# A change to a kernel

A Trainium2 kernel in raw Bass. Each change is traced through the code before it is run; then its result is given, and at the end why.

## The inputs

From the reference program:

~~~python
D_MODEL = 1024
BATCH = 1
SEQ = 512
DEPTH = 2
N_MIXERS = 4
D_FF = 2816
NORM_EPS = 1e-6
N_SUBLAYERS = 3
N_ADA = 3 * N_SUBLAYERS
POOL_WINDOWS = (2, 4, 8, 16)
POOL_GROUP = D_MODEL // len(POOL_WINDOWS)
POOL_MAX_W = max(POOL_WINDOWS)
FOX_HEADS = 16
FOX_HEAD_DIM = D_MODEL // FOX_HEADS
FOX_BLOCK = 128
S5_GROUP = 16
S5_GROUPS = D_MODEL // S5_GROUP
S5_STATE = 64
S5_DT_MIN = 1e-3
S5_DT_MAX = 1e-1
CONV_WIDTH = 3
LAYERS_PER_MIXER = tuple(len(range(m, DEPTH, N_MIXERS)) for m in range(N_MIXERS))
HEAD_DIM = 64
A_HEADS = 8
B_HEADS = 4
DILATED_CONFIGS = ((128, 1), (512, 4), (2048, 16))
MAX_WINDOW = 2048
Q_BLOCK = 128
A_WIDTH = A_HEADS * HEAD_DIM
B_QK_WIDTH = B_HEADS * 2 * HEAD_DIM
B_V_WIDTH = B_HEADS * 2 * HEAD_DIM
ATTN_IN = 3 * A_WIDTH + 2 * B_QK_WIDTH + B_V_WIDTH
ATTN_OUT = A_WIDTH + B_V_WIDTH
ATTN_SPLITS = (A_WIDTH, 2 * A_WIDTH, 3 * A_WIDTH, 3 * A_WIDTH + B_QK_WIDTH, 3 * A_WIDTH + 2 * B_QK_WIDTH)
LRU_WIDTH = D_MODEL
LRU_BLOCKS = 8
def setup_inputs(seed=0):
    out = dict(first_inputs(seed))
    for name, value in second_inputs(seed + 1).items():
        if name != "x":
            out[name + "_2"] = value
    return out
def setup_inputs(seed=0):
    import zlib
    import numpy as np
    out = dict(_drawn_inputs(seed))
    spreads = {}
    factors = {'norm_g': 3.893,
     'pool_scale': 3.228,
     'fox_q_gain': 8.0,
     'fox_k_gain': 8.0,
     'attn_norm_2': 3.626,
     'a_q_norm_2': 32.708,
     'a_k_norm_2': 40.372,
     'b_q_norm_2': 7.292,
     'b_k_norm_2': 7.352,
     'b_sub_norm_2': 157.857,
     'b_lam_q1_2': 32.448,
     'b_lam_k1_2': 200.0,
     'rec_norm_2': 20.439,
     'rec_conv_b_2': 13.783,
     'rec_gate_a_b_2': 58.646,
     'rec_gate_x_b_2': 57.278,
     'ffn_norm_2': 18.45,
     'ffn_conv_b_2': 31.924}
    for name, (base, spread) in spreads.items():
        noise = np.random.default_rng([zlib.crc32(name.encode()), seed]).standard_normal(out[name].shape)
        drawn = base * np.exp(spread * noise) if base else spread * noise
        out[name] = __import__('jax').numpy.asarray(drawn.astype(out[name].dtype))
    for name, factor in factors.items():
        out[name] = (out[name] * factor).astype(out[name].dtype)
    return out
~~~

## The kernel

This version passes the check below. Parts that the changes do not touch are left out, as marked.

~~~python
from contextlib import ExitStack, nullcontext
import numpy as np
import concourse.bass as bass
from concourse import mybir
F32, F32R, BF16, I32 = mybir.dt.float32, mybir.dt.float32r, mybir.dt.bfloat16, mybir.dt.int32
ALU = mybir.AluOpType
ACT = mybir.ActivationFunctionType
S, D, KT = 512, 1024, 8
DFF, FFN2 = 2816, 3072
NSUB = 6
ADA = 3 * D
EPS = 1e-6
RING = 4
# ... lines 14 to 16 left out
SEG = [0, 128, 384, 768, 1280]
# ... lines 18 to 20 left out
KT_AT = (0, 4, 7, 9)
# ... lines 22 to 24 left out
TURN_BANK = 5
# ... lines 26 to 28 left out
SUM_SLOT = 3
HALF = S // 2
STAT = 256
# ... lines 32 to 60 left out
def h_parts(nm):
    m = nm["m"]
    return [(k, h) for h in range(2) for k in range(m)] + [(k, None) for k in range(m, KT)]
def make_plan(upto=None):
# ... lines 65 to 73 left out
    seq += [("norm", dict(s=None, gain="attn_norm", gcol=0)), ("attproj", dict(fox=False)),
# ... lines 75 to 78 left out
            ("norm", dict(s=None, gain="ffn_norm", gcol=KT)),
            ("ffn", dict(gate=None, conv=1, halves=[(6, 12), (6, 12)]))]
    if upto is not None:
        seq = seq[:upto]
    seq.append(("finish", {}))
    at = dict(c=0, g=0, n=0, x=0, e=0, cv=0, q=0, a=0, o=0, sq=0, sa=0, h=0, ht=0, td=0)
    plan = []
    for i, (kind, f) in enumerate(seq):
        normed = i + 1 < len(seq) and seq[i + 1][0] == "norm"
        full = FULL_TILES[kind] if normed else 4
        st = dict(f, kind=kind, full=full, **at)
        plan.append(st)
        add = dict.fromkeys(at, 0)
        if kind == "start":
            add.update(g=2, x=6)
        elif kind == "norm":
# ... lines 95 to 101 stand in the diff
                add["g"] += ng + 2
                add["e"] += ng
                add["x"] += 6
                if f["conv"] is not None:
                    add["cv"] += ng
            if full < 4:
                add["x"] += 4 - full
                add["td"] = tail_signals(nt, full)[2]
        elif kind == "poolmix":
            add.update(c=2, g=4, x=10)
        elif kind == "attproj":
            add.update(c=24 + f["fox"], g=6, q=4)
        elif kind == "attend":
            add.update(g=1, a=HEADS, o=KT - 1)
        elif kind == "project":
            add.update(c=8, g=2, x=9, td=tail_signals(8, full)[2])
# ... lines 118 to 123 left out
    for st, after in zip(plan, plan[1:] + [None]):
# ... lines 125 to 128 left out
def build(nc, A, out, upto=None):
    plan, NCH = make_plan(upto)
    ctx = ExitStack()
    with ctx:
        def sb(name, shape, dt=F32, at=None):
            return (at or ctx).enter_context(nc.sbuf_tensor(name, shape, dt))
        def sem(name):
            return ctx.enter_context(nc.semaphore(name))
        raw = sb("raw", [128, RING, 1024])
        wh = sb("wh", [128, RING, 1024], F32R)
        wl = sb("wl", [128, RING, 1024], F32R)
        X = sb("X", [128, KT, S])
        HH = sb("HH", [128, KT, S], F32R)
        HL = sb("HL", [128, KT, S], F32R)
# ... lines 143 to 151 left out
        with ExitStack() as temps:
            WK = sb("WK", [128, 4, S], F32, temps)
            SG = sb("SG", [128, 2, S], F32, temps)
            PR = sb("PR", [128, 2, S], F32, temps)
            HT = sb("HT", [128, 2, S], F32, temps)
            bands = sb("bands", [128, 1280], F32, temps)
        PTS = sb("PTS", [128, 20, 128])
# ... lines 159 to 179 left out
        QB = arena[:, 0:4096].rearrange("p (k t) -> p k t", k=KT)
        KB = arena[:, 4096:8192].rearrange("p (k t) -> p k t", k=KT)
        VB = arena[:, 8192:12288].rearrange("p (k c) -> p k c", k=4)
# ... lines 183 to 187 left out
        SP_ = accf[:, 0:5120].rearrange("p (s c) -> p s c", s=4)
# ... lines 189 to 192 left out
        ZT = arena[:, 0:4096].rearrange("p (a c) -> p a c", a=4)
# ... lines 194 to 210 left out
        PS = [ctx.enter_context(nc.psum_tensor(f"PS{i}", [128, 4, 512], F32)) for i in range(2)]
# ... lines 212 to 223 left out
        raw_full = [sem(f"raw_full{r}") for r in range(RING)]
        ada0_in = [sem(f"ada0_in{i}") for i in range(8)]
        ada_in = [sem(f"ada_in{i}") for i in range(ADA_RING)]
        bias_in = [sem(f"bias_in{i}") for i in range(4)]
        hi_done, lo_done, chunk_used, bank_free = (sem(n) for n in (
            "hi_done", "lo_done", "chunk_used", "bank_free"))
        par_in, x_in, bands_in, const_done = (sem(n) for n in (
            "par_in", "x_in", "bands_in", "const_done"))
        cond_done, ada0_step, ada_step = (sem(n) for n in ("cond_done", "ada0_step", "ada_step"))
# ... lines 233 to 240 stand in the diff
            "gate_act", "act_hi", "a_ready", "conv_base", "tap_done", "prod"))
        qk_square, qk_stat, qk_var, qk_root, qk_done, v_half = (sem(n) for n in (
            "qk_square", "qk_stat", "qk_var", "qk_root", "qk_done", "v_half"))
        qk_hi, qk_lo, f_read = (sem(n) for n in ("qk_hi", "qk_lo", "f_read"))
        f_neg, f_exp, f_log, cum_done, cum_out = (sem(n) for n in (
            "f_neg", "f_exp", "f_log", "cum_done", "cum_out"))
        score_done, s_ready, p_ready, tr_done, pt_act, pt_vec = (sem(n) for n in (
            "score_done", "s_ready", "p_ready", "tr_done", "pt_act", "pt_vec"))
        pv_done, pv_read, sub_normed, o_turned, o_hi, o_ready = (sem(n) for n in (
            "pv_done", "pv_read", "sub_normed", "o_turned", "o_hi", "o_ready"))
        bias_masked, rz_ready, combined, sub_summed, rz_spread, rz_copied = (sem(n) for n in (
            "bias_masked", "rz_ready", "combined", "sub_summed", "rz_spread", "rz_copied"))
        pool_step, sub_root = (sem(n) for n in ("pool_step", "sub_root"))
        lam_dot, lam_exp, sp_neg, sp_exp = (sem(n) for n in (
            "lam_dot", "lam_exp", "sp_neg", "sp_exp"))
        mixed, mixed_all, pooled = (sem(n) for n in ("mixed", "mixed_all", "pooled"))
        rc_base, rc_tap, rc_conv, rc_hi, rc_ready = (sem(n) for n in (
            "rc_base", "rc_tap", "rc_conv", "rc_hi", "rc_ready"))
        gate_used, gates_done, tanh_done, exp_done, t_read, root_done = (sem(n) for n in (
            "gate_used", "gates_done", "tanh_done", "exp_done", "t_read", "root_done"))
        ix_done, y_done, gelu_ready, y_prod, y_hi = (sem(n) for n in (
            "ix_done", "y_done", "gelu_ready", "y_prod", "y_hi"))
        out_rows, out_vec, out_act, out_done = (sem(n) for n in (
# ... lines 264 to 266 left out
        def norm_at(nm, h):
            return 2 * nm["n"] + h if nm["n"] else 1
        def part_of(tile, h):
            return tile[:, cols(h)] if h is not None else tile.rearrange("p (h t) -> p h t", h=2)
        def root_bank(ps, h):
            return ps[:, 2 + h, 0:HALF] if h is not None else ps[:, 2:4, 0:HALF]
# ... lines 273 to 283 left out
        def _(sp):
# ... lines 285 to 309 left out
            rows = out[0].rearrange("(a p) c -> p a c", p=128)
# ... lines 311 to 385 left out
        def _(act):
            at = dict(split=0)
            F = nc.scalar.activation
            def split(c, dc=0):
# ... lines 390 to 393 left out
                F(wh[:, r, :], raw[:, r, :], ACT.Copy).then_inc(hi_done, 1)
            def split_until(n):
                while at["split"] < min(n, NCH):
                    split(at["split"])
                    at["split"] += 1
# ... lines 399 to 403 left out
            F(identb[:, :], ident[:, :], ACT.Copy).then_inc(const_done, 1)
            F(maskb[:, :], maskf[:, :], ACT.Copy).then_inc(const_done, 1)
            F(bonesr[:, :], bones[:, :], ACT.Copy).then_inc(const_done, 1)
# ... lines 407 to 410 left out
            def square(nm, k, h=None):
                i = x_parts(nm).index((k, h))
                if k == 3 or (k == 7 and h != 0):
                    act.wait_ge(bank_free, nm["g"] - 1 + k // 4)
                else:
                    act.wait_ge(x_ready, x_count(nm, i))
                if i >= 4:
                    act.wait_ge(sq_added, nm["sa"] + i - 3)
                slot = (i - 1) % 3 if i >= 1 and k else SUM_SLOT
                F(WK[:, slot, cols(h)], X[:, k, cols(h)], ACT.Square).then_inc(sq_ready, 1)
            def seed(nm, h):
                act.wait_ge(mean_ready, norm_at(nm, h))
                a = slice(2 * h, 2 * h + 2) if nm["n"] else slice(0, 4)
# ... lines 424 to 430 stand in the diff
                src = HT[:, j % 2, cols(h)]
                if nm["s"] is not None:
                    F(HH[:, k, cols(h)], src, ACT.Identity, bias=mod[:, nm["s"], k:k + 1]).then_inc(hh_done, 1)
                else:
                    F(HH[:, k, cols(h)], src, ACT.Copy).then_inc(hh_done, 1)
            def norm_head(nm):
                halved = range(4 + nm["full"], KT)
# ... lines 438 to 481 left out
            def hidden_group(st, e, g, c_end, cv, j, dt, it):
                act.wait_ge(chunk_used, c_end + it * 8)
                if st["conv"] is None:
                    F(SG[:, :, :], PS[g % 2][:, 0:2, :], ACT.Silu).then_inc(gate_act, 1)
                else:
                    for t in range(4):
                        col = COL["ffnconv"] + ((st["conv"] * 12 + j) * 4 + t) * 4
                        if isinstance(it, int):
                            w2, b = par[:, col + 2:col + 3], par[:, col + 3:col + 4]
                        else:
                            w2 = par[:, bass.ds(it * 32 + (col + 2), 1)]
                            b = par[:, bass.ds(it * 32 + (col + 3), 1)]
                        F(WK[:, t, :], PS[g % 2][:, t, :], ACT.Identity, bias=b, scale=w2).then_inc(conv_base, 1)
                    act.wait_ge(bank_free, g + 1 + it * 2)
                    F(SG[:, :, :], WK[:, 0:2, :], ACT.Gelu_apprx_tanh).then_inc(gate_act, 1)
                if st["conv"] is None:
                    act.wait_ge(bank_free, g + 1 + it * 2)
                else:
                    act.wait_ge(prod, cv + 1 + it * 2)
                dst = AH[:, dt:dt + 2, :] if isinstance(dt, int) else AH[:, bass.ds(dt, 2), :]
                F(dst, PR[:, :, :], ACT.Copy).then_inc(act_hi, 1)
            for st in plan:
                kind, c, g = st["kind"], st["c"], st["g"]
                if kind == "norm":
                    m = st["m"]
# ... lines 507 to 515 stand in the diff
                        seed(st, 1)
                        if m == KT:
                            h_hi(st, m - 1)
                        else:
                            split_until(c + 3)
                        for j in range(m, 2 * m):
                            h_hi(st, j)
                        if m < KT:
                            split_until(c + RING)
                        for j in range(2 * m, m + KT):
                            h_hi(st, j)
                elif kind == "ffn":
                    e, cv, j = st["e"], st["cv"], 0
# ... lines 529 to 541 stand in the diff
                            split_until(c + 4 + RING)
                            hidden_group(st, e, g, c + 4, cv, j, 4 * pairs, 0)
                            e, cv, g, c, j = e + 1, cv + 1, g + 1, c + 4, j + 1
                        for half in range(2):
                            if half == 1 and c + nt // 2 == c_last:
                                tilewise_tail(st, c, nt)
                            else:
# ... lines 549 to 551 left out
                elif kind == "poolmix":
                    for part in range(2):
                        act.wait_ge(chunk_used, c + part + 1)
                        F(ZT[:, 0:2, 512 * part:512 * part + 512], PS[(g + part) % 2][:, 0:2, :], ACT.Copy).then_inc(mixed, 1)
# ... lines 556 to 562 left out
                elif kind == "attproj":
                    def square_hi(idx, t):
                        act.wait_ge(qk_square, idx + 1)
                        F(SH[:, t, :], WK[:, t, :], ACT.Copy).then_inc(qk_hi, 1)
                    for i in range(4):
# ... lines 568 to 580 left out
                        for t in range(4):
                            F(dst[:, t, :], PS[g % 2][:, t, :], ACT.Copy).then_inc(act_step, 1)
# ... lines 583 to 588 left out
                        for p in range(2):
                            if p == 0:
                                act.wait_ge(qk_var, q + 1)
                            else:
                                act.wait_ge(bank_free, g + 1)
                            F(PR[:, :, :], SG[:, :, :], ACT.Abs_reciprocal_sqrt).then_inc(qk_root, 1)
# ... lines 595 to 749 left out
        def _(dve):
            at = dict(split=0, step=0, ada=0)
            TT, TS, STT = nc.vector.tensor_tensor, nc.vector.tensor_scalar, nc.vector.scalar_tensor_tensor
# ... lines 753 to 760 left out
            def split_until(n):
                while at["split"] < min(n, NCH):
                    split(at["split"])
                    at["split"] += 1
# ... lines 765 to 804 left out
            def add_out(st, g, c_end, first, gate):
                dve.wait_ge(chunk_used, c_end)
                for t in range(4):
# ... lines 808 to 813 left out
                    ins.then_inc(x_ready if t < 3 else bank_free, 1)
            def ada_sum(tile, s, j):
                return nc.vector.tensor_tensor_reduce(tile, tile, condb, 1.0, 0.0, ALU.mult, ALU.add, mod[:, s, j:j + 1])
            def ada0(k):
                for m in (2 * k, 2 * k + 1):
                    dve.wait_ge(ada0_in[m % 8], 16 * (m // 8 + 1))
                    ada_sum(ADA0[:, m % 8, :], 0, k if m % 2 else 8 + k).then_inc(ada0_step, 1)
            def ada0_done(k, n):
                dve.wait_ge(ada0_step, 2 * (k + n))
                scale = mod[:, 0, 8 + k:8 + k + n]
                link(TT(mod[:, 0, k:k + n], mod[:, 0, k:k + n], P("adab", k, n), ALU.add))
                link(TT(scale, scale, P("adab", 8 + k, n), ALU.add))
                link(STT(scale, scale, 1.0, P("ng", k, n), ALU.add, ALU.mult))
# ... lines 827 to 836 left out
            def add_square(nm, k, h=None):
                i = x_parts(nm).index((k, h))
                dve.wait_ge(sq_ready, nm["sq"] + i + 1)
                if i > 1:
                    dve.wait_ge(sq_added, nm["sa"] + i - 1)
                total = WK[:, SUM_SLOT, cols(h)]
                TT(total, total, WK[:, (i - 1) % 3, cols(h)], ALU.add).then_inc(sq_added, 1)
            def norm_mean(nm, h):
                if nm["n"]:
                    dve.wait_ge(sq_used, norm_at(nm, h) - 1)
# ... lines 847 to 851 left out
            def norm_root(nm, h):
                a = slice(2 * h, 2 * h + 2) if nm["n"] else slice(0, 4)
                v, y, t_ = st4[:, 0, a], st4[:, 1, a], st4[:, 2, a]
                dve.wait_ge(seed_ready, norm_at(nm, h))
                link(TT(t_, v, y, ALU.mult))
                link(STT(t_, t_, -0.5, y, ALU.mult, ALU.mult))
                STT(y, t_, 1.5, y, ALU.add, ALU.mult).then_inc(root_ready, 1)
            def h_scale(nm, j):
                (k, h), s = h_parts(nm)[j], nm["s"]
                gain = mod[:, s, 8 + k:9 + k] if s is not None else P(nm["gain"], nm["gcol"] + k)
                if j in (0, nm["m"]):
# ... lines 863 to 870 stand in the diff
                ht, hh, hl = HT[:, j % 2, cols(h)], HH[:, k, cols(h)].bitcast(F32), HL[:, k, cols(h)]
                if s is not None:
                    STT(hl, ht, mod[:, s, k:k + 1], hh, ALU.add, ALU.subtract).then_inc(h_ready, 1)
                else:
                    TT(hl, ht, hh, ALU.subtract).then_inc(h_ready, 1)
            def norm_head(nm, add_x):
                halved = range(4 + nm["full"], KT)
# ... lines 878 to 982 left out
            def pair_sums(pair, i, fox):
# ... lines 984 to 992 left out
                for qt in (3, 2, 1, 0):
                    first, second = (SP_[:, slot + u, SEG[qt]:SEG[qt + 1]] for u in range(2))
                    STT(first, second, rz[:, slot + 1, qt:qt + 1], first, ALU.mult, ALU.add).then_inc(combined, 1)
            def hidden_group(st, e, g, cv, j, dt, it):
                dve.wait_ge(a_ready, e + 1 + it * 2)
                if st["conv"] is None:
                    dve.wait_ge(gate_act, e + 1 + it * 2)
                    TT(PR[:, :, :], SG[:, :, :], PS[g % 2][:, 2:4, :], ALU.mult).then_inc(bank_free, 1)
                else:
                    for tap in (1, 0):
                        sh = 2 - tap
                        for t in range(4):
                            col = COL["ffnconv"] + ((st["conv"] * 12 + j) * 4 + t) * 4 + tap
                            w = par[:, col:col + 1] if isinstance(it, int) else par[:, bass.ds(it * 32 + col, 1)]
                            dve.wait_ge(conv_base if tap else tap_done, 4 * cv + t + 1 + it * 8)
                            y = WK[:, t, sh:S]
                            ins = STT(y, PS[g % 2][:, t, 0:S - sh], w, y, ALU.mult, ALU.add)
                            if tap:
                                ins.then_inc(tap_done, 1)
                            elif t == 3:
                                ins.then_inc(bank_free, 1)
                    dve.wait_ge(gate_act, e + 1 + it * 2)
                    TT(PR[:, :, :], SG[:, :, :], WK[:, 2:4, :], ALU.mult).then_inc(prod, 1)
                dve.wait_ge(act_hi, e + 1 + it * 2)
                dst, hi = ((AL[:, dt:dt + 2, :], AH[:, dt:dt + 2, :]) if isinstance(dt, int) else
                           (AL[:, bass.ds(dt, 2), :], AH[:, bass.ds(dt, 2), :]))
                TT(dst, PR[:, :, :], hi.bitcast(F32), ALU.subtract).then_inc(a_ready, 1)
            for st in plan:
                kind, c, g = st["kind"], st["c"], st["g"]
                if kind == "start":
                    dve.wait_ge(cond_done, 1)
                    for k in range(4):
                        ada0(k)
                    ada0_done(0, 4)
                elif kind == "norm":
                    m = st["m"]
# ... lines 1029 to 1053 stand in the diff
                        if m == KT:
                            h_scale(st, 4)
                            h_scale(st, 5)
                            h_lo(st, 4)
                        norm_mean(st, 1)
                        if m == KT:
                            h_scale(st, 6)
                            h_lo(st, 5)
                        norm_root(st, 1)
                        if m == KT:
                            h_scale(st, 7)
                            h_lo(st, 6)
                            h_lo(st, 7)
                        h_scale(st, m)
                        for j in range(m + 1, m + KT):
                            h_scale(st, j)
# ... lines 1070 to 1075 left out
                elif kind == "ffn":
                    e, cv, j = st["e"], st["cv"], 0
# ... lines 1078 to 1080 left out
                    for ng, nt in st["halves"]:
                        if ada:
                            for u in range(ng):
# ... lines 1084 to 1087 left out
                                e, cv, g, c, j = e + 1, cv + 1, g + 1, c + 4, j + 1
                            ada_until(min(ada, at["ada"] + 1))
                        pairs = 0 if ada else ng // 2
# ... lines 1091 to 1097 left out
                        e, cv, g, c, j = e + 2 * pairs, cv + 2 * pairs, g + 2 * pairs, c + 8 * pairs, j + 2 * pairs
                        if ng % 2 and not ada:
                            split_until(c + 4 + RING)
                            hidden_group(st, e, g, cv, j, 4 * pairs, 0)
                            e, cv, g, c, j = e + 1, cv + 1, g + 1, c + 4, j + 1
# ... lines 1103 to 1239 left out
                elif kind == "rec":
# ... lines 1241 to 1257 left out
                    g0 = g
# ... lines 1259 to 1329 left out
        def _(pe):
            MM = nc.tensor.matmul
            def unit(c, half, g, operands, first, last, dc=0, swap=False, lo_after=None, signal=None, after_halves=False):
                r = c % RING
                if half == 0:
                    pe.wait_ge(lo_done, dc + (c + 1))
                def weights(part, j):
                    return part[:, r, 512 * half + 128 * j:512 * half + 128 * j + 128]
                if lo_after:
                    for j in range(4):
                        MM(PS[g % 2][:, j, :], weights(wh, j), operands(j)[0], start=first, stop=False)
                        MM(PS[g % 2][:, j, :], weights(wl, j), operands(j)[0], start=False, stop=False)
                    pe.wait_ge(*lo_after)
                    for j in range(4):
                        mm = MM(PS[g % 2][:, j, :], weights(wh, j), operands(j)[1], start=False, stop=last)
                else:
                    for j in range(4):
                        xh, xl = operands(j)
                        if swap:
                            w = slice(512 * half, 512 * half + 512)
                            trio = ((xh, wh[:, r, w]), (xh, wl[:, r, w]), (xl, wh[:, r, w]))
                        else:
                            trio = ((weights(wh, j), xh), (weights(wh, j), xl), (weights(wl, j), xh))
                        for i, (l, x) in enumerate(trio):
                            mm = MM(PS[g % 2][:, j, :], l, x, start=(first and i == 0), stop=(last and i == 2),
                                    skip_group_check=after_halves)
                if half == 1:
                    mm.then_inc(chunk_used, 1)
                elif signal:
                    mm.then_inc(signal, 1)
            def group(c, g, n, tiles, ready=None, inserts=None, dc=0, dg=0, swap=False, skip_after=99, nm=None):
                m = nm["m"] if nm else 0
                if m:
                    halved_units(c, g, nm, inserts, skip_after)
                elif g >= 2:
                    pe.wait_ge(bank_free, dg + (g - 1))
                for k in range(m, n):
                    lo_after = None
                    for s_, v in (ready(k) if ready else ()):
                        if k == 0 and s_ is h_ready and not swap:
                            lo_after = (s_, v)
                            pe.wait_ge(hh_done, v)
                        else:
                            pe.wait_ge(s_, v)
                    unit(c + k // 2 + (k > skip_after), k % 2, g, lambda j: tiles(k, j), k == 0, k == n - 1, dc, swap, lo_after,
# ... lines 1375 to 1380 stand in the diff
                    for k in range(m):
                        cc, at_ = c + k // 2 + (k > skip_after), nm["h"] + h * m + k + 1
                        if k % 2 == 0:
                            pe.wait_ge(lo_done, cc + 1)
                        hh, hl = HH[:, k, cols(h)], HL[:, k, cols(h)]
                        first = h == 0 and k == 0
                        def weights(part, j):
                            o = 512 * (k % 2) + 128 * j
                            return part[:, cc % RING, o:o + 128]
                        pe.wait_ge(hh_done, at_)
                        if first:
                            pe.wait_ge(x_ready, nm["x"])
                            for j in range(4):
                                if j == 3:
                                    pe.wait_ge(bank_free, g - 1)
                                MM(ps[:, j, cols(h)], weights(wh, j), hh, start=True, stop=False, skip_group_check=True)
                                MM(ps[:, j, cols(h)], weights(wl, j), hh, start=False, stop=False, skip_group_check=True)
                        pe.wait_ge(h_ready, at_)
                        for j in range(4):
                            o = ps[:, j, cols(h)]
                            mm = MM(o, weights(wh, j), hl, start=False, stop=False, skip_group_check=True)
                            if not first:
                                MM(o, weights(wh, j), hh, start=False, stop=False, skip_group_check=True)
                                mm = MM(o, weights(wl, j), hh, start=False, stop=False, skip_group_check=True)
# ... lines 1405 to 1408 left out
                        if h == 1 and k % 2 == 1:
                            mm.then_inc(chunk_used, 1)
# ... lines 1411 to 1416 left out
            def square_sums(nm, h):
                ps = PS[nm["g"] % 2]
                pe.wait_ge(sq_added, nm["sa"] + x_parts(nm).index((7, h)))
                for a in (2 * h, 2 * h + 1):
                    mm = MM(ps[:, 2 + h, STAT + a:STAT + a + 1], WK[:, SUM_SLOT, 128 * a:128 * a + 128], ones[:, 0:1],
                            start=True, stop=True, skip_group_check=True)
                mm.then_inc(sq_used, 1)
            def first_sums(nm):
                pe.wait_ge(x_ready, 3)
                for k in range(KT):
                    pe.wait_ge(sq_ready, nm["sq"] + k + 1)
                    slot = (k - 1) % 3 if k else SUM_SLOT
                    for a in range(4):
                        mm = MM(PS[nm["g"] % 2][:, 2, STAT + a:STAT + a + 1], WK[:, slot, 128 * a:128 * a + 128], ones[:, 0:1],
# ... lines 1431 to 1433 left out
            def spread_root(nm, h):
                ps, halves = PS[nm["g"] % 2], (h,) if nm["n"] else (0, 1)
                pe.wait_ge(root_ready, norm_at(nm, h))
                for a in (a for half in halves for a in (2 * half, 2 * half + 1)):
                    o = 128 * (a % 2)
                    mm = MM(ps[:, 2 + a // 2, o:o + 128], st4[:, 1, a:a + 1].broadcast_to((128, 128)), ident[:, :],
                            start=True, stop=True, skip_group_check=True)
                mm.then_inc(rb_ready, 1)
            def turn_back(g, half):
                pe.wait_ge(bank_free, g - 1 + half)
                for a in range(4):
                    for k in range(4):
                        mm = nc.tensor.transpose(PS[(g + half) % 2][:, a, 128 * k:128 * k + 128],
# ... lines 1447 to 1490 left out
            def value_mms(pair, i, fox, g):
                bank, slot, col = attend_bank(6, g), 2 * (pair % 2), 128 * tile_of(fox, i)
                pe.wait_ge(pt_act, before(pair + 1, 2, 2))
                if plain(fox, i):
# ... lines 1495 to 1497 left out
                    for qt in range(4):
                        for u in range(2):
                            mm = MM(attend_bank(7, g)[64 * u:64 * u + 64, 128 * qt:128 * qt + 128],
# ... lines 1501 to 1504 left out
                if plain(fox, i):
                    for kt in range(4):
                        for u in range(2):
                            at_, n = 10 * u + KT_AT[kt], 4 - kt
                            mm = MM(bank[64 * u:64 * u + 64, 128 * kt:512], VB[:, kt, col + 64 * u:col + 64 * u + 64],
                               PTS[:, at_:at_ + n, :].rearrange("p n q -> p (n q)"), start=(kt == 0), stop=(kt == 3),
                               skip_group_check=True)
                else:
                    for qt in range(4):
                        for kt in range(qt + 1):
                            mm = MM(bank[:, 128 * qt:128 * qt + 128], PTS[:, KT_AT[kt] + qt - kt, :], VB[:, kt, col:col + 128],
                                    start=(kt == 0), stop=(kt == qt), skip_group_check=True)
                mm.then_inc(pv_done, 1)
            def transposes(pair, i, fox, g):
# ... lines 1519 to 1524 left out
                for r, (bank, _) in enumerate(t_rounds(fox, i)):
# ... lines 1526 to 1533 left out
                    for m, (u, kt, qt) in enumerate(blocks[4 * r:4 * r + 4]):
                        mm = nc.tensor.transpose(attend_bank(bank, g)[:, 128 * m:128 * m + 128],
                                                 SP_[:, 2 * (pair % 2) + u, SEG[qt] + 128 * kt:SEG[qt] + 128 * kt + 128],
                                                 ident[:, :])
                    mm.then_inc(tr_done, 1)
            def turn_pair(pair, i, fox, g):
# ... lines 1540 to 1542 left out
                for qt in range(4):
                    mm = nc.tensor.transpose(attend_bank(TURN_BANK, g)[:, 128 * qt:128 * qt + 128],
                                             OT[:, pair % 2, qt, :], ident[:, :])
                mm.then_inc(o_turned, 1)
            def h_tile(k, j):
                return HH[:, k, :], HL[:, k, :]
# ... lines 1549 to 1552 left out
            for st in plan:
                kind, c, g, n = st["kind"], st["c"], st["g"], st["n"]
                h_ready_at = lambda k: [(h_ready, st["h"] - KT + k + 1)]
                nm = plan[plan.index(st) - 1] if kind in ("ffn", "attproj", "rec", "poolmix") else None
                if kind == "start":
                    pe.wait_ge(x_in, 16)
                    for k in range(KT):
                        for a in range(4):
                            mm = nc.tensor.transpose(PS[k // 4][:, k % 4, 128 * a:128 * a + 128],
                                                     XIN[:, a, 128 * k:128 * k + 128], ident[:, :])
                        mm.then_inc(xt_done, 1)
                elif kind == "norm":
                    if st["m"] == 0:
                        first_sums(st)
                        pe.wait_ge(bank_free, g)
                        spread_root(st, 0)
                        keep_busy(g, 5)
                elif kind == "ffn":
                    e = st["e"]
                    c_last = c + sum(4 * ng + nt for ng, nt in st["halves"])
# ... lines 1573 to 1580 stand in the diff
                                group(c + 4 * u, g + u, KT, h_tile, dc=it * 8, dg=it * 2)
                        c, g, e2 = c + 8 * pairs, g + 2 * pairs, e2 + 2 * pairs
                        if ng % 2:
                            group(c, g, KT, h_tile)
                            c, g, e2 = c + 4, g + 1, e2 + 1
                        for half in range(2):
                            if half == 1 and c + nt // 2 == c_last:
                                tilewise(st, c, g, nt, lambda j, k: (AH[:, k, :], AL[:, k, :]))
                            else:
                                group(c, g, nt, a_tile, (lambda k: [(a_ready, e + k // 2 + 2)]))
                            c, g = c + nt // 2, g + 1
                        e = e2
                elif kind == "poolmix":
                    for h in range(2):
                        for part in range(2):
# ... lines 1596 to 1598 left out
                            else:
                                pe.wait_ge(bank_free, g + part - 1)
                            r, ps = (c + part) % RING, PS[(g + part) % 2]
                            for kk in range(4):
                                k, w = 4 * part + kk, slice(256 * kk, 256 * kk + 256)
                                pe.wait_ge(h_ready, nm["h"] + KT * h + k + 1)
                                for a in (2 * h, 2 * h + 1):
                                    o, t = ps[:, a, 256 * (kk // 2):256 * (kk // 2) + 256], slice(128 * a, 128 * a + 128)
                                    for i, (l, x) in enumerate(((HH[:, k, t], wh[:, r, w]), (HH[:, k, t], wl[:, r, w]),
                                                                (HL[:, k, t], wh[:, r, w]))):
                                        mm = MM(o, l, x, start=(kk == 0 and i == 0), stop=(kk == 3 and i == 2),
                                                skip_group_check=True)
# ... lines 1611 to 1614 left out
                            if h == 1:
                                mm.then_inc(chunk_used, 1)
                    nm = st["next"]
                    pe.wait_ge(bands_in, 16)
                    def pool(d, h=None):
                        half, j, o = d // 4, d % 4, d // 2 * 2 * BAND
                        for b in {None: (0, 1, 2, 3), 0: (0, 1), 1: (1, 2, 3)}[h]:
# ... lines 1622 to 1624 left out
                            mm = MM(PS[(g + 2 + half) % 2][:, j, 128 * b + lo:128 * b + hi], ZT[:, b, 128 * d:128 * d + 128],
                                    bands[:, w + lo:w + hi], start=(b == (1 if h else 0)),
                                    stop=(b == (1 if h == 0 else 3)), skip_group_check=True)
                        mm.then_inc(pooled, 1)
# ... lines 1629 to 1641 left out
                elif kind == "attproj":
# ... lines 1643 to 1650 left out
                    def forget(c=c, g=g):
# ... lines 1652 to 1655 left out
                        for k in range(KT):
                            w = slice(128 * k, 128 * k + 128)
                            for i, (l, x) in enumerate(((wh[:, r, w], HH[:, k, :]), (wh[:, r, w], HL[:, k, :]),
                                                        (wl[:, r, w], HH[:, k, :]))):
                                mm = MM(PS[(g + 1) % 2][:, 0, :], l, x, start=(k == 0 and i == 0), stop=(k == KT - 1 and i == 2))
                        mm.then_inc(chunk_used, 1)
                    inserts = None
                    for i in range(6):
                        ready = h_ready_at if i == 0 else None
# ... lines 1665 to 1685 left out
                elif kind == "attend":
                    p0, fox = st["a"] // 2, st["fox"]
                    for i in range(PAIRS + 2):
# ... lines 1689 to 1696 left out
                        if i == 1:
                            pe.wait_ge(bank_free, g)
# ... lines 1699 to 1702 left out
                elif kind == "project":
                    if st["src"] == "attend":
# ... lines 1705 to 1708 left out
                        def ready(k):
                            if k == KT - 1:
                                return [(bank_free, ga + 1)]
                            return [(o_ready, st["o"] - (KT - 1) + max(k + 1, KT - 2))]
                    else:
                        order = range(KT)
                        def ready(k):
                            return [(o_ready, st["o"] - KT + k + 1)]
                    group(c, g, KT, lambda k, j: h_tile(order[k], j), ready)
                    tilewise(st, c + 4, g + 1, KT, lambda j, k: (HH[:, k, :], HL[:, k, :]))
                elif kind == "rec":
                    group(c, g, KT, h_tile, h_ready_at, nm=nm)
                    tilewise(st, c + 4, g + 1, KT, lambda j, k: (HH[:, k, :], HL[:, k, :]))
                    ca, cb, g0 = c + 8, c + 13, g
                    def gates(c, i, half, t, read):
                        def go():
                            pe.wait_ge(bank_free, g0 + 2 + read)
# ... lines 1726 to 1733 left out
def _pack(inp):
    f = {k: np.asarray(v) for k, v in inp.items()}
    units = []
    def rows(w, k):
        return w[128 * k:128 * k + 128]
    def dense(w, cols, order=None):
        for c in cols:
            for k in order or range(w.shape[0] // 128):
                units.append(rows(w, k)[:, c:c + 512])
    def tilewise(w, c):
        nk = w.shape[0] // 128
        blocks = [rows(w, k)[:, c + 128 * j:c + 128 * j + 128] for j in range(4) for k in range(nk)]
        for i in range(0, len(blocks), 4):
            units.append(np.concatenate(blocks[i:i + 4], 1))
# ... lines 1748 to 1761 stand in the diff
                tilewise(part, 512)
            else:
                dense(part, (512,))
# ... lines 1765 to 1771 stand in the diff
    ffn(wi[0, 1], wo[0, 1], h1)
    ffn(wi[1, 0], wo[1, 0], h1)
    forget = np.zeros((128, KT, 128), np.float32)
    forget[:, :, :HEADS] = fx[:, 3 * D:].reshape(KT, 128, HEADS).transpose(1, 0, 2)
    dense(fx, (0,))
    units[-2:-2] = [forget.reshape(128, 1024)[:, :512], forget.reshape(128, 1024)[:, 512:]]
    dense(fx, range(512, 3 * D, 512))
    project(f["fox_w_o"][0])
    ffn(wi[1, 1], wo[1, 1], h1)
    dense(f["attn_w_in_2"][0], (0, 512, 1536, 2048, 1024, 2560))
    project(f["attn_w_out_2"][0], SECOND)
    ffn(f["ffn_w_up_2"][0], f["ffn_w_down_2"][0], h2)
# ... lines 1784 to 1864 left out
~~~

## The check

Each version is built for the chip and then run in the instruction-level simulator with its race detector on. The run must end, and the outputs must be finite and agree with the reference within bounds. A version can fail by a data race, a semaphore race, a deadlock, NaN or inf, wrong values, a read of memory that it has not written, or a refusal by the build. The simulator fills memory that was never written with NaN and refuses most reads of bytes that still belong to an earlier tile.

## Change 1, to the kernel above

~~~diff
--- before.py
+++ after.py
@@ -95,7 +95,7 @@
             st["full"] = plan[-2]["full"]
             st["m"] = 0 if st["s"] == 0 else 8 if seq[i + 1][0] == "poolmix" else 4
             n_x, n_h = len(x_parts(st)), len(h_parts(st))
-            add.update(g=1, n=1, sq=n_x, sa=n_x - 1, h=n_h, ht=n_h - 1)
+            add.update(g=1, n=1, sq=n_x, sa=n_x - 1, h=n_h, ht=n_h - (st["m"] > 0))
         elif kind == "ffn":
             for ng, nt in f["halves"]:
                 add["c"] += 4 * ng + nt
@@ -233,8 +233,8 @@
         xt_done, x_ready, sq_ready, sq_added, sq_used, mean_ready = (sem(n) for n in (
             "xt_done", "x_ready", "sq_ready", "sq_added", "sq_used", "mean_ready"))
         tile_done = sem("tile_done")
-        seed_ready, root_ready, rb_ready = (sem(n) for n in (
-            "seed_ready", "root_ready", "rb_ready"))
+        seed_ready, root_ready, rb_ready, rb_copied = (sem(n) for n in (
+            "seed_ready", "root_ready", "rb_ready", "rb_copied"))
         ht_done, hh_done, h_ready, vec_step, act_step = (sem(n) for n in (
             "ht_done", "hh_done", "h_ready", "vec_step", "act_step"))
         gate_act, act_hi, a_ready, conv_base, tap_done, prod = (sem(n) for n in (
@@ -424,7 +424,7 @@
                 F(st4[:, 1, a], st4[:, 0, a], ACT.Abs_reciprocal_sqrt).then_inc(seed_ready, 1)
             def h_hi(nm, j):
                 k, h = h_parts(nm)[j]
-                if j < len(h_parts(nm)) - 1:
+                if j < len(h_parts(nm)) - 1 or not nm["m"]:
                     act.wait_ge(ht_done, nm["ht"] + j + 1)
                 else:
                     act.wait_ge(bank_free, nm["g"] + 1)
@@ -507,9 +507,21 @@
                     if m == 0:
                         split_until(1)
                         seed(st, 0)
-                        split_until(c + RING)
-                        for j in range(KT):
-                            h_hi(st, j)
+                        split_until(2)
+                        act.wait_ge(rb_ready, norm_at(st, 0))
+                        F(part_of(PR[:, 1, :], None), root_bank(PS[g % 2], None), ACT.Copy).then_inc(rb_copied, 1)
+                        h_hi(st, 0)
+                        split_until(3)
+                        h_hi(st, 1)
+                        h_hi(st, 2)
+                        split_until(4)
+                        h_hi(st, 3)
+                        h_hi(st, 4)
+                        split_until(5)
+                        h_hi(st, 5)
+                        split_until(6)
+                        h_hi(st, 6)
+                        h_hi(st, 7)
                     else:
                         for j in range(4, m - 1):
                             h_hi(st, j)
@@ -529,13 +541,20 @@
                     c_last = c + sum(4 * ng + nt for ng, nt in st["halves"])
                     for ng, nt in st["halves"]:
                         pairs = ng // 2
+                        if e == 0:
+                            split_until(c + 4 + RING)
+                            hidden_group(st, 0, g, c + 6, cv, 0, 0, 0)
+                            split_until(c + 8 + RING)
+                            hidden_group(st, 1, g + 1, c + 8, cv, 1, 2, 0)
+                            e, g, c, j, pairs = 2, g + 2, c + 8, 2, pairs - 1
+                        dt = 2 * j if e == 2 else 0
                         with act.Fori(0, pairs) as it:
                             for u in range(2):
                                 base = at["split"]
                                 for cc in range(base + 4 * u, base + 4 * u + 4):
                                     split(cc, it * 8)
                                 hidden_group(st, e + u, g + u, c + 4 * (u + 1), cv + u, j + u,
-                                             it * 4 + 2 * u, it)
+                                             it * 4 + (dt + 2 * u), it)
                         at["split"] += 8 * pairs
                         e, cv, g, c, j = e + 2 * pairs, cv + 2 * pairs, g + 2 * pairs, c + 8 * pairs, j + 2 * pairs
                         if ng % 2:
@@ -863,8 +882,9 @@
                     dve.wait_ge(rb_ready, norm_at(nm, h or 0))
                 if j >= 2:
                     dve.wait_ge(h_ready, nm["h"] + j - 1)
-                STT(part_of(HT[:, j % 2, :], h), part_of(X[:, k, :], h), gain, root_bank(PS[nm["g"] % 2], h),
-                    ALU.mult, ALU.mult).then_inc(ht_done if j < len(h_parts(nm)) - 1 else bank_free, 1)
+                root = root_bank(PS[nm["g"] % 2], h) if nm["m"] or j == 0 else part_of(PR[:, 1, :], None)
+                STT(part_of(HT[:, j % 2, :], h), part_of(X[:, k, :], h), gain, root,
+                    ALU.mult, ALU.mult).then_inc(ht_done if j < len(h_parts(nm)) - 1 or not nm["m"] else bank_free, 1)
             def h_lo(nm, j):
                 (k, h), s = h_parts(nm)[j], nm["s"]
                 dve.wait_ge(hh_done, nm["h"] + j + 1)
@@ -1029,25 +1049,26 @@
                     if m == 0:
                         norm_mean(st, 0)
                         norm_root(st, 0)
-                        for k in range(KT):
+                        h_scale(st, 0)
+                        split_until(1)
+                        dve.wait_ge(rb_copied, 1)
+                        dve.wait_ge(ht_done, st["ht"] + 1)
+                        dve.sem_inc(bank_free, 1)
+                        h_scale(st, 1)
+                        h_lo(st, 0)
+                        split_until(2)
+                        for k in (2, 3):
                             h_scale(st, k)
-                            if k >= 1:
-                                h_lo(st, k - 1)
-                            if k == 0:
-                                split_until(1)
-                                ada0(4)
-                                ada0_done(4, 1)
-                            elif k == 1:
-                                split_until(2)
-                            elif k == 3:
-                                ada0(5)
-                                ada0_done(5, 1)
-                                split_until(3)
-                            elif k == 5:
-                                ada0(6)
-                                split_until(4)
-                                ada0(7)
-                                ada0_done(6, 2)
+                            h_lo(st, k - 1)
+                        h_lo(st, 3)
+                        split_until(3)
+                        for k in range(4, KT):
+                            ada0(k)
+                            ada0_done(k, 1)
+                            h_scale(st, k)
+                            split_until(k if k < 7 else 6)
+                            if k < 7:
+                                h_lo(st, k)
                         h_lo(st, KT - 1)
                     else:
                         split_until(c + 2)
@@ -1375,6 +1396,21 @@
                          after_halves=m > 0)
                     if inserts and k in inserts:
                         inserts[k]()
+            def first_groups(c, g, ready):
+                for k0 in (0, 4):
+                    for u in range(2):
+                        if k0 == 0:
+                            pe.wait_ge(bank_free, g + u - 1)
+                        for k in range(k0, k0 + 4):
+                            lo_after = None
+                            for s_, v in ready(k) if u == 0 else ():
+                                if k == 0:
+                                    lo_after = (s_, v)
+                                    pe.wait_ge(hh_done, v)
+                                else:
+                                    pe.wait_ge(s_, v)
+                            unit(c + k0 + 2 * u + (k - k0) // 2, k % 2, g + u, lambda j: h_tile(k, j), k == 0, k == KT - 1,
+                                 lo_after=lo_after, after_halves=True)
             def halved_units(c, g, nm, inserts, skip_after):
                 ps, m = PS[g % 2], nm["m"]
                 for h in range(2):
@@ -1573,8 +1609,11 @@
                     for ng, nt in st["halves"]:
                         pairs, e2 = ng // 2, e
                         if nm:
-                            group(c, g, KT, h_tile, h_ready_at, nm=nm)
-                            group(c + 4, g + 1, KT, h_tile)
+                            if nm["m"]:
+                                group(c, g, KT, h_tile, h_ready_at, nm=nm)
+                                group(c + 4, g + 1, KT, h_tile)
+                            else:
+                                first_groups(c, g, h_ready_at)
                             c, g, e2, pairs, nm = c + 8, g + 2, e2 + 2, pairs - 1, None
                         with pe.Fori(0, pairs) as it:
                             for u in range(2):
@@ -1748,14 +1787,14 @@
     def project(w, order=None):
         dense(w, (0,), order)
         tilewise(w, 512)
-    def ffn(w_in, w_out, halves):
+    def ffn(w_in, w_out, halves, begin=0):
         width, g0, k0 = w_in.shape[1] // 2, 0, 0
+        begun = [(g, k) for ks in (range(4), range(4, KT)) for g in range(begin) for k in ks]
         for ng, nt in halves:
-            for g in range(g0, g0 + ng):
-                for k in range(KT):
-                    a = 256 * g
-                    units.append(np.concatenate([rows(w_in, k)[:, a:a + 256],
-                                                 rows(w_in, k)[:, width + a:width + a + 256]], 1))
+            for g, k in (begun if g0 == 0 else []) + [(g, k) for g in range(g0, g0 + ng) if g >= begin for k in range(KT)]:
+                a = 256 * g
+                units.append(np.concatenate([rows(w_in, k)[:, a:a + 256],
+                                             rows(w_in, k)[:, width + a:width + a + 256]], 1))
             part = w_out[128 * k0:128 * (k0 + nt)]
             dense(part, (0,))
             if k0:
@@ -1765,7 +1804,7 @@
             g0, k0 = g0 + ng, k0 + nt
     h1, h2 = [(6, 12), (5, 10)], [(6, 12), (6, 12)]
     wi, wo, fx = f["ffn_w_in"], f["ffn_w_out"], f["fox_w_in"][0]
-    ffn(wi[0, 0], wo[0, 0], h1)
+    ffn(wi[0, 0], wo[0, 0], h1, begin=2)
     pw = f["pool_w"][0]
     for w in pw:
         units.append(np.concatenate([rows(w, 0), rows(w, 1)], 1))
~~~

### Trace

1. The hunks in order.
 - Plan: for a norm with m=0, `ht` advances by n_h=8 instead of 7.
 - New semaphore `rb_copied`.
 - ACT `h_hi`: with m=0 every j waits on `ht_done`.
 - ACT norm: splits are interleaved with `h_hi`, and a copy of PSUM `root_bank` goes into `PR[:, 1, :]`.
 - ACT ffn: the first two groups (e=0) are unrolled, with `dt` shifted for the loop.
 - DVE `h_scale`: for j>0 the root comes from PR, and the last j signals `ht_done`.
 - DVE norm: new order, and `dve.sem_inc(bank_free, 1)`.
 - PE: `first_groups`, which interleaves two groups over PS[1] and PS[0].
 - `_pack`: the unit order of the first ffn, `begin=2`.

2. Counts. For m=0, `h_parts` gives eight (k, None) parts. All eight `h_scale` calls now increment `ht_done`, so a base of 8 for the next norm is right. The norm still adds g=1. Its `bank_free` count now comes from `sem_inc` instead of `h_scale(7)`, so the total is unchanged. `start` adds g=2, so the norm has g=2 (PS[0]) and the ffn has c=0, g=3.

3. Packing against PE. `begun` for begin=2 is g0 k0-3, g1 k0-3, g0 k4-7, g1 k4-7. Two units make a chunk. PE uses `c + k0 + 2 * u + (k - k0) // 2`: chunks 0,1 (u=0), 2,3 (u=1), 4,5 (u=0), 6,7 (u=1). These match. Group 0 ends when `chunk_used` is 6 and group 1 at 8, the c_end values ACT passes. Later groups are filtered by `g >= begin`. For begin=0 `begun` is empty, so the old order stands.

4. PSUM reuse. Group g=3 uses PS[1] and waits `bank_free` 2. Group g=4 uses PS[0], where the norm root lies, and waits 3. That third count is the `sem_inc`, which stands behind `dve.wait_ge(rb_copied, 1)` and `dve.wait_ge(ht_done, st["ht"] + 1)`, so both root reads are complete. Each PS slice j is its own 2 KiB bank, so the pause of group 0 while group 1 starts clears no bit of group 0. The k=0 matmuls alone have `start`; k=7 alone has `stop`.

5. PE operand waits. For u=0 each k waits `h_ready` k+1 (k=0 first takes `hh_done` 1, with the low part after `h_ready` 1). For u=1 no wait is made, but u=0 has already passed h_ready 4, and later 8. `unit` waits `lo_done` chunk+1 at half 0. Covered.

6. Does the new split order deadlock? ACT: split 0, seed, split 1, copy, hi0, split 2, hi1, hi2, split 3, hi3, hi4, split 4, hi5, split 5, hi6, hi7. DVE: scale0, split 0, scale1, lo0, split 1, scale2, lo1, scale3, lo2, lo3, split 2, then scale4, split 3, lo4, scale5, split 4, lo5, scale6, split 5, lo6, scale7, lo7.
 - lo3 needs hi3, which needs ACT split 3 (the first ring pass) and scale3, both ahead.
 - Reusing ring slot 0 for chunk 4 needs chunk 0 used: `lo_done` 1 and `h_ready` 2, given by split 0 and lo1.
 - Chunk 5 needs chunk 1 used: `h_ready` 4, given by lo3.
 - hi5 needs scale5, which precedes DVE split 4; hi6 needs scale6, which precedes DVE split 5.
 No cycle. The exact waits in `split` and the SP load order are left out. The ADA0 slots for m=8..15 reuse those consumed in `start`, and at ada0(4) DVE has done three splits where the old code had done one, so the printed lines show no new dependence.

7. HT reuse. `h_scale(j)` waits `h_ready` j-1, which is lo(j-2). For j=4 that is 3, and lo2 and lo3 are already issued. For j=7 it is 6, and lo5 precedes. lo7 is issued once, after the loop. Gains: `ada0_done(k, 1)` stands before `h_scale(k)` for k=4..7, and its results pass through `link`.

8. PR. ACT writes [128,2,256] from `ps[:, 2:4, 0:HALF]`; DVE reads the same shape from j=1 on, after `rb_copied` 1. All are fp32 operands starting at partition 0. The next PR write is DVE `hidden_group`, behind `gate_act`, ACT's `chunk_used` 6 and PE's `h_ready` 8; lo7 waits hi7, which waits `ht_done` 8, so the scale7 read is finished. Other aliases of PR lie in lines left out; PTS, placed after the temps, serves the later attention.

9. ACT ffn. At entry split=6. `split_until(8)` needs chunks 2 and 3 used, then group 0 waits chunk_used 6. `split_until(12)` needs up to chunk 7 used. Then e=2, g=5, c=8, pairs=2, base=12=c+4, as the old loop had 4=c+4. `dt`=4, so destinations are 4,6 at it=0 and 8,10 at it=1: the 12 tiles are filled. Group c_end is 12 at u=0. After the loop c=24, e=6. The second half has e=6, so neither new branch acts. The DVE loop is unrolled under `ada`; its split lines are left out, but `split_until` tolerates six already done.

10. Do ACT and DVE read one PSUM bank together? DVE `h_scale(0)` reads `root_bank(PS[0], None)` after `rb_ready` 1, and the ACT copy reads the same banks 2 and 3 after `rb_ready` 1. Nothing orders the two. The Trainium skill's PSUM page says two engines on one bank and quadrant collide, reads against reads included. On silicon this is a hazard. As a memory race it is not one: neither access writes. Whether the check's detector counts concurrent reads as a bank conflict cannot be settled from the printed lines. The printed passing code mostly hands different banks to the two engines, so it gives no relief. This stays open.

11. Semaphore order. `sem_inc` on `bank_free` comes after the two start counts (the squares that feed the root waited on them) and before the first ffn count, on the same engine. The PE wait at 3 can be met by it alone. `rb_copied` has one increment and one waiter.

12. Weighing. Counts, packing, ring, HT reuse and PR ordering all close. The riskiest access is group 1's write over the root banks, closed by the waits before `dve.sem_inc(bank_free, 1)`. The open fault found is the unordered read pair of step 10. Two reads change no data, so a pass is forecast narrowly.

Verdict before the run: it passes the check (chance of passing: 58 in 100).

### Result

The version failed with a data race.

~~~text
PsumBankConflict: PSUM bank conflict (core 0): Activation READ(PS0) and the earlier DVE READ(PS0) both use PSUM bank 2, partitions 0-31, and nothing orders them: the earlier instruction is DVE instruction #55 and engine Activation is only synchronized with DVE instructions through #54.
Prior Instruction I-4381 : DVE TensorScalarPtr wait:S[rb_ready]>=1 out=[dt.float32@HT_set:[[1024, 128], [1, 512]]] in=[dt.float32@X_set:[[4096, 128], [1, 512]], dt.float32@mod_set+8:[[144, 128], [1, 1]], dt.float32@PS0_set+1024:[[2048, 128], [512, 2], [1, 256]]] op0=AluOpType.mult reverse0=False op1=AluOpType.mult reverse1=False apply_transpose=False is_tensor_scalar_addr=False is_scalar_tensor_tensor=True is_tensor_tensor_scan=False negate_second_output=False  update:S[ht_done]++1
Current Instruction I-737 : ACT Activation wait:S[rb_ready]>=1 out=[dt.float32@PR_set+512:[[1024, 128], [1, 512]]] in=[dt.float32@PS0_set+1024:[[2048, 128], [512, 2], [1, 256]], 0, 1, 0] func=ActivationFunctionType.Copy  update:S[rb_copied]++1
~~~

## Why change 1 failed

Another version passed the same check. Against the failing version:

~~~diff
--- before.py
+++ after.py
@@ -508,9 +508,8 @@
                         split_until(1)
                         seed(st, 0)
                         split_until(2)
-                        act.wait_ge(rb_ready, norm_at(st, 0))
+                        h_hi(st, 0)
                         F(part_of(PR[:, 1, :], None), root_bank(PS[g % 2], None), ACT.Copy).then_inc(rb_copied, 1)
-                        h_hi(st, 0)
                         split_until(3)
                         h_hi(st, 1)
                         h_hi(st, 2)
@@ -1052,7 +1051,6 @@
                         h_scale(st, 0)
                         split_until(1)
                         dve.wait_ge(rb_copied, 1)
-                        dve.wait_ge(ht_done, st["ht"] + 1)
                         dve.sem_inc(bank_free, 1)
                         h_scale(st, 1)
                         h_lo(st, 0)
@@ -1358,11 +1356,11 @@
                     return part[:, r, 512 * half + 128 * j:512 * half + 128 * j + 128]
                 if lo_after:
                     for j in range(4):
-                        MM(PS[g % 2][:, j, :], weights(wh, j), operands(j)[0], start=first, stop=False)
-                        MM(PS[g % 2][:, j, :], weights(wl, j), operands(j)[0], start=False, stop=False)
+                        MM(PS[g % 2][:, j, :], weights(wh, j), operands(j)[0], start=first, stop=False, skip_group_check=after_halves)
+                        MM(PS[g % 2][:, j, :], weights(wl, j), operands(j)[0], start=False, stop=False, skip_group_check=after_halves)
                     pe.wait_ge(*lo_after)
                     for j in range(4):
-                        mm = MM(PS[g % 2][:, j, :], weights(wh, j), operands(j)[1], start=False, stop=last)
+                        mm = MM(PS[g % 2][:, j, :], weights(wh, j), operands(j)[1], start=False, stop=last, skip_group_check=after_halves)
                 else:
                     for j in range(4):
                         xh, xl = operands(j)
~~~

After the root is spread into PS0, two engines read it. DVE's `h_scale(st, 0)` still takes `root_bank(PS[nm["g"] % 2], h)` for j == 0, and the new ACT copy reads `root_bank(PS[g % 2], None)`. Both waits in the message are `S[rb_ready]>=1`, so one PE increment releases both. ACT's copy has no wait on DVE instruction #55, and `dve.wait_ge(rb_copied, 1)` stands behind that DVE read. The operands coincide: PS0 with `[512, 2], [1, 256]`, beginning in bank 2. The checker counts two reads by different engines in one bank and quadrant as a conflict, as the message states.

The repair's first hunk cures it. `h_hi(st, 0)` waits `ht_done` at `nm["ht"] + 1`, which `h_scale(st, 0)` increments on completion; the copy follows that wait on ACT. `rb_copied` then implies that the DVE read is over, so the second hunk can drop DVE's own `ht_done` wait before `sem_inc`.

On a chip this is harmful if the reads overlap: the Trainium skill's PSUM page measures ScalarE-read with VectorE-read raising `PSUM_COLLISION` and returning mostly wrong data. No chip run is shown.

The trace in hindsight. Step 10 found the exact pair and quoted the rule, then left it open with "As a memory race it is not one: neither access writes", and step 12 forecast a pass. The assumption was that the detector might exempt reads. The cited page says "reads against reads included", and that was available before the run; the check's list of failures names a data race but does not mention a PSUM bank conflict. The shared `rb_ready` wait in the removed `act.wait_ge(rb_ready, norm_at(st, 0))` and in `h_scale` left no order to find.

Step 10's remark that the passing code mostly uses different banks was not what protected it: there only DVE read the root, and `bank_free` came from its last `h_scale`.

Step 11 says PE's wait at 3 is met by `sem_inc` alone; with the printed totals that holds. Step 4 is sound for the order of the root reads before group 1, but it did not look at the `lo_after` matmuls, which lacked `skip_group_check`; whether they would have failed is not run.

To carry over. When a change gives a second engine a read of a PSUM bank, look for a wait between the two engines' reads; a common producer semaphore releases both and orders neither.
